# A change to a kernel

A Trainium2 kernel in Tile. Each change is traced through the code before it is run; then its result is given, and at the end why.

## The reference

~~~python
import numpy as np
def setup_inputs():
    return {
        "x": np.random.randn(8192, 8192).astype(np.float32),
    }
def reference(x: np.ndarray) -> np.ndarray:
    return np.linalg.norm(x, ord=np.inf, axis=1)
import numpy as _np_drawn
_drawn = setup_inputs
def setup_inputs():
    _np_drawn.random.seed(28297910)
    return _drawn()
~~~

## The kernel

This version passes the check below.

~~~python
from contextlib import ExitStack
import concourse.bass as bass
import concourse.tile as tile
from concourse import bass_utils, mybir
from concourse.masks import make_identity
from concourse._compat import with_exitstack
COOLDOWN = (
    [[4096, 4096]] * 7
    + [[4096, 2048, 2048]]
    + [[2048, 2048, 2048, 2048]]
    + [[2048, 2048, 1536, 1280, 1280]]
)
@with_exitstack
def kernel_body(
    ctx: ExitStack,
    tc: tile.TileContext,
    x: bass.AP,
    out: bass.AP,
):
    nc = tc.nc
    P = 128
    n_rows, n_cols = x.shape
    assert n_rows % P == 0
    T = n_rows // P
    if n_cols == 8192 and T >= len(COOLDOWN):
        chunks = [[n_cols]] * (T - len(COOLDOWN)) + COOLDOWN
    else:
        chunks = [[n_cols]] * T
    x_t = x.rearrange("(t p) m -> t p m", p=P)
    pool = ctx.enter_context(tc.tile_pool(name="sbuf", bufs=5))
    single = ctx.enter_context(tc.tile_pool(name="single", bufs=1))
    psum_pool = ctx.enter_context(tc.tile_pool(name="psum", bufs=1, space=bass.MemoryType.PSUM))
    res = single.tile([P, T], mybir.dt.float32)
    maxch = max(len(c) for c in chunks)
    if maxch > 1:
        partial = single.tile([P, maxch], mybir.dt.float32)
    for t in range(T):
        ch = chunks[t]
        assert sum(ch) == n_cols
        xt = pool.tile([P, n_cols], x.dtype)
        off = 0
        for h, w in enumerate(ch):
            dst = res[:, t : t + 1] if len(ch) == 1 else partial[:, h : h + 1]
            nc.sync.dma_start(
                out=xt[:, off : off + w],
                in_=x_t[t, :, off : off + w],
            )
            nc.vector.tensor_reduce(
                out=dst,
                in_=xt[:, off : off + w],
                axis=mybir.AxisListType.X,
                op=mybir.AluOpType.max,
                apply_absolute_value=True,
            )
            off += w
        if len(ch) > 1:
            nc.vector.tensor_reduce(
                out=res[:, t : t + 1],
                in_=partial[:, : len(ch)],
                axis=mybir.AxisListType.X,
                op=mybir.AluOpType.max,
            )
    ident = single.tile([P, P], mybir.dt.float32)
    make_identity(nc, ident)
    res_t_psum = psum_pool.tile([T, P], mybir.dt.float32)
    nc.tensor.transpose(res_t_psum, res, ident)
    res_t = single.tile([T, P], mybir.dt.float32)
    nc.vector.tensor_copy(out=res_t, in_=res_t_psum)
    nc.sync.dma_start(out=out.rearrange("(t p) -> t p", p=P), in_=res_t)
_INS = ['x']
_OUTS = [((8192,), 'float32')]
def kernel(**inputs):
    import numpy as _np
    import concourse.bacc as _bacc
    import concourse.tile as _tile
    from concourse import mybir as _mybir
    from concourse.bass_utils import run_bass_kernel_spmd as _run
    nc = _bacc.Bacc("TRN2", target_bir_lowering=False, num_devices=1)
    arrays, args = {}, []
    for name in _INS:
        a = _np.ascontiguousarray(inputs[name])
        if a.dtype.kind in "iu":
            a = a.astype(_np.int64)
        arrays[f"in_{name}_dram"] = a
        args.append(nc.dram_tensor(f"in_{name}_dram", a.shape, _mybir.dt.from_np(a.dtype), kind="ExternalInput").ap())
    for i, (shape, dtype) in enumerate(_OUTS):
        dt = _mybir.dt.from_np(_np.dtype(dtype))
        args.append(nc.dram_tensor(f"out_{i}_dram", shape, dt, kind="ExternalOutput").ap())
    with _tile.TileContext(nc) as tc:
        kernel_body(tc, *args)
    r = _run(nc, [arrays], core_ids=[0])
    got = tuple(r.results[0][f"out_{i}_dram"] for i in range(len(_OUTS)))
    return got[0]
~~~

## The check

Each version is built for the chip and then run in the instruction-level simulator with its race detector on. The run must end, and the outputs must be finite and agree with the reference within bounds. A version can fail by a data race, a semaphore race, a deadlock, NaN or inf, wrong values, a read of memory that it has not written, or a refusal by the build. The simulator fills memory that was never written with NaN and refuses most reads of bytes that still belong to an earlier tile. Tile gives a tile its slot at its first write; tiles of one tag take their slots in the order in which the code first writes them, while other ready work may be reordered; a deadlock over slots is found when the kernel is built.

## Change 1, to the kernel above

~~~diff
--- before.py
+++ after.py
@@ -1,15 +1,88 @@
 from contextlib import ExitStack
 import concourse.bass as bass
 import concourse.tile as tile
-from concourse import bass_utils, mybir
+from concourse import mybir
 from concourse.masks import make_identity
 from concourse._compat import with_exitstack
-COOLDOWN = (
-    [[4096, 4096]] * 7
-    + [[4096, 2048, 2048]]
-    + [[2048, 2048, 2048, 2048]]
-    + [[2048, 2048, 1536, 1280, 1280]]
-)
+P = 128
+R = 2
+RING = 3 * 16384
+PAD = 16
+SEMS = 8
+LOAD = (1.1775e-3, 0.075)
+REDUCE = (1.0417e-3, 0.060)
+ROWS = 18
+FIRST = 576
+SNAP = 0.9
+GRAIN = 64
+def tail_loads(n_cols, big):
+    slack = 0.0
+    lag = REDUCE[0] * FIRST + REDUCE[1]
+    loads = []
+    left = ROWS * n_cols
+    while left:
+        room = lag + slack
+        w = FIRST if not loads else 0
+        n = 0
+        while not w or (loads and n):
+            n += 1
+            start = (left - 1) // n_cols * n_cols - (n - 1) * n_cols
+            fit = int((room - REDUCE[1] * n) / REDUCE[0])
+            w = max(w, min(fit, left - start) // GRAIN * GRAIN)
+            if fit <= left - start or start <= 0:
+                break
+        w = max(GRAIN, min(w, big, left))
+        row = (left - w + n_cols - 1) // n_cols * n_cols
+        if loads and left - row >= SNAP * w:
+            w = left - row
+        n = (left - 1) // n_cols - (left - w) // n_cols + 1
+        slack += (LOAD[0] - REDUCE[0]) * w + LOAD[1] - REDUCE[1] * n
+        loads.append(w)
+        left -= w
+    return loads[::-1]
+class Pieces:
+    def __init__(self, tc, ring):
+        self.tc, self.nc, self.ring, self.head = tc, tc.nc, ring, 0
+        self.sems = [tc.alloc_semaphore(f"loaded{i}") for i in range(SEMS)]
+        self.started = self.reduced = 0
+        self.last = []
+    def room(self, w):
+        if self.head + w > RING:
+            self.head = 0
+        at = self.head
+        self.head += w
+        return at
+    def load(self, at, w, src):
+        i = self.started
+        self.started += 1
+        ins = self.nc.sync.dma_start(out=self.ring[:, at : at + w], in_=src)
+        ins.then_inc(self.sems[i % SEMS], 16)
+        self.tc.no_tile_sem_insts.add(ins.ins.name)
+        self.tc.declare_no_dep(ins.ins, group="loads", reason="a reduction stands in between")
+        self.tc.add_to_no_dep_group("loads", ins.ins)
+        if i >= SEMS:
+            self.tc.add_manual_dep(
+                ins.ins,
+                self.last[i - SEMS].name,
+                mybir.DependencyInfo(mybir.DependencyClass.Sync, mybir.DependencyReason.DATA),
+                reason="the semaphore counts one load at a time",
+            )
+    def reduce(self, pairs):
+        i = self.reduced
+        self.reduced += 1
+        for k, (dst, src) in enumerate(pairs):
+            ins = self.nc.vector.tensor_reduce(
+                out=dst,
+                in_=src,
+                axis=mybir.AxisListType.X,
+                op=mybir.AluOpType.max,
+                apply_absolute_value=True,
+            )
+            if k == 0:
+                ins.wait_op(self.sems[i % SEMS], 16 * (i // SEMS + 1), "sem-ge")
+            self.tc.declare_no_dep(ins.ins, group="loads", reason="waits on the load's semaphore")
+        self.last.append(ins.ins)
+        return ins
 @with_exitstack
 def kernel_body(
     ctx: ExitStack,
@@ -18,55 +91,91 @@
     out: bass.AP,
 ):
     nc = tc.nc
-    P = 128
+    f32 = mybir.dt.float32
     n_rows, n_cols = x.shape
-    assert n_rows % P == 0
-    T = n_rows // P
-    if n_cols == 8192 and T >= len(COOLDOWN):
-        chunks = [[n_cols]] * (T - len(COOLDOWN)) + COOLDOWN
-    else:
-        chunks = [[n_cols]] * T
-    x_t = x.rearrange("(t p) m -> t p m", p=P)
-    pool = ctx.enter_context(tc.tile_pool(name="sbuf", bufs=5))
+    tail = tail_loads(n_cols, R * n_cols)
+    split = n_rows - ROWS * P
+    n_big = split // (R * P)
+    x_big = x[:split].rearrange("(t p r) m -> t p (r m)", p=P, r=R)
+    x_tail = x[split:].rearrange("(p r) m -> p (r m)", p=P)
     single = ctx.enter_context(tc.tile_pool(name="single", bufs=1))
-    psum_pool = ctx.enter_context(tc.tile_pool(name="psum", bufs=1, space=bass.MemoryType.PSUM))
-    res = single.tile([P, T], mybir.dt.float32)
-    maxch = max(len(c) for c in chunks)
-    if maxch > 1:
-        partial = single.tile([P, maxch], mybir.dt.float32)
-    for t in range(T):
-        ch = chunks[t]
-        assert sum(ch) == n_cols
-        xt = pool.tile([P, n_cols], x.dtype)
-        off = 0
-        for h, w in enumerate(ch):
-            dst = res[:, t : t + 1] if len(ch) == 1 else partial[:, h : h + 1]
-            nc.sync.dma_start(
-                out=xt[:, off : off + w],
-                in_=x_t[t, :, off : off + w],
-            )
-            nc.vector.tensor_reduce(
-                out=dst,
-                in_=xt[:, off : off + w],
-                axis=mybir.AxisListType.X,
-                op=mybir.AluOpType.max,
-                apply_absolute_value=True,
-            )
-            off += w
-        if len(ch) > 1:
-            nc.vector.tensor_reduce(
-                out=res[:, t : t + 1],
-                in_=partial[:, : len(ch)],
-                axis=mybir.AxisListType.X,
-                op=mybir.AluOpType.max,
-            )
-    ident = single.tile([P, P], mybir.dt.float32)
+    psum_pool = ctx.enter_context(
+        tc.tile_pool(name="psum", bufs=1, space=bass.MemoryType.PSUM)
+    )
+    ring = single.tile([P, RING + PAD], f32)
+    ident = single.tile([P, P], f32)
+    res_big = single.tile([P, n_big, R], f32)
+    res_tail = single.tile([P, ROWS], f32)
     make_identity(nc, ident)
-    res_t_psum = psum_pool.tile([T, P], mybir.dt.float32)
-    nc.tensor.transpose(res_t_psum, res, ident)
-    res_t = single.tile([T, P], mybir.dt.float32)
-    nc.vector.tensor_copy(out=res_t, in_=res_t_psum)
-    nc.sync.dma_start(out=out.rearrange("(t p) -> t p", p=P), in_=res_t)
+    pieces = Pieces(tc, ring)
+    for t in range(n_big):
+        at = pieces.room(R * n_cols)
+        pieces.load(at, R * n_cols, x_big[t])
+        buf = ring[:, at : at + R * n_cols]
+        pieces.reduce([(res_big[:, t, :], buf.rearrange("p (r m) -> p r m", r=R))])
+    line = single.tile([n_big, P, R], f32)
+    for r in range(R):
+        ps = psum_pool.tile([n_big, P], f32, name=f"ps{r}")
+        nc.tensor.transpose(ps, res_big[:, :, r], ident)
+        nc.scalar.copy(out=line[:, :, r], in_=ps)
+    parts = []
+    col = 0
+    for i, w in enumerate(tail):
+        c = 0
+        while c < w:
+            row = (col + c) // n_cols
+            n = min(w - c, (row + 1) * n_cols - col - c)
+            parts.append((row, i, c, n))
+            c += n
+        col += w
+    of_row = [[q for q in parts if q[0] == row] for row in range(ROWS)]
+    behind = len(of_row[-1]) - 1
+    dst = {}
+    for row, own in enumerate(of_row):
+        if row == ROWS - 1:
+            for k, q in enumerate(own[:-1]):
+                dst[q] = ring[:, RING + k : RING + k + 1]
+            dst[own[-1]] = res_tail[:, row : row + 1]
+        elif len(own) == 1:
+            dst[own[0]] = res_tail[:, row : row + 1]
+        else:
+            some = single.tile([P, len(own)], f32, name=f"parts{row}")
+            for k, q in enumerate(own):
+                dst[q] = some[:, k : k + 1]
+    col = 0
+    for i, w in enumerate(tail):
+        final = i == len(tail) - 1
+        at = RING - w if final else pieces.room(w)
+        pieces.load(at, w, x_tail[:, col : col + w])
+        col += w
+        own = [q for q in parts if q[1] == i]
+        done = pieces.reduce(
+            [
+                (dst[q], ring[:, at + q[2] : at + q[2] + q[3] + (behind if q == parts[-1] else 0)])
+                for q in own
+            ]
+        )
+        for row in range(ROWS - 1):
+            if len(of_row[row]) > 1 and of_row[row][-1][1] == i:
+                best = dst[of_row[row][0]]
+                more = [dst[q] for q in of_row[row][1:]]
+                while more:
+                    two, more = more[:2], more[2:]
+                    to = best if more else res_tail[:, row : row + 1]
+                    nc.gpsimd.tensor_scalar(
+                        out=to,
+                        in0=best,
+                        scalar1=two[0],
+                        scalar2=two[1] if len(two) == 2 else None,
+                        op0=mybir.AluOpType.max,
+                        **(dict(op1=mybir.AluOpType.max) if len(two) == 2 else {}),
+                    )
+    tc.declare_fence(done.ins, group="loads")
+    nc.sync.dma_start(
+        out=out[:split].rearrange("(t q) -> t q", q=P * R),
+        in_=line.rearrange("t p r -> t (p r)"),
+    )
+    nc.sync.dma_start(out=out[split:].rearrange("(p r) -> p r", p=P), in_=res_tail)
 _INS = ['x']
 _OUTS = [((8192,), 'float32')]
 def kernel(**inputs):
~~~

### Trace

1. Hunks in order.
- Imports: `bass_utils` and `COOLDOWN` go; constants `R=2`, `RING=49152`, `PAD=16`, `SEMS=8`, `ROWS=18` arrive.
- `tail_loads`: widths of the tail loads.
- `Pieces`: semaphores `loaded0..7`; `room` is the ring head; `load` takes the DMA out of Tile's semaphores; `reduce` waits by hand.
- Body: pool `sbuf` goes; new tiles `ring`, `res_big`, `res_tail`; 23 big loads.
- Transposes into `ps0`, `ps1`; ScalarE copies into `line`.
- `parts`, `dst`, tiles `parts{row}`, pad columns of `ring`.
- Tail loop with GpSimd merges, `declare_fence`, two stores.

2. Shapes and space. `split` = 8192 − 2304 = 5888, `n_big` = 5888/256 = 23 exactly. Bytes per partition: `ring` 49168×4 = 196672, `ident` 512, `line` 1024, `res_big` 184→192, `res_tail` 72→96, at most 17 `parts` tiles of 32 = 544. Total 199040. The Trainium skill, "SBUF — State Buffer", gives about 208 KiB (212992) usable, which leaves 13 KiB. `ps0` and `ps1` are 512 bytes each, one bank apiece.

3. Layout. `res_big[p,t,r]` is row t·256+2p+r. The transpose gives `ps[t,p]`, so `line[t,p,r]` flattened as `(p r)` is index 2p+r, matching `out[:split]` with q=256. Tail row p·18+r sits in `res_tail[p,r]`, matching `(p r) -> p r`. TensorE writes PSUM, ScalarE reads it, and GpSimd touches SBUF only, in fp32, with both pointer scalars of one dtype.

4. `tail_loads`, from the end backwards, `left` = 147456.
- Load 1: `w=576`, loop skipped. slack = 0.0001358·576+0.015 = 0.0932.
- Load 2: room = 0.66+0.0932; fit = int(0.6932/0.0010417) = 665 → 640.
- Then 704, 832, 960, 1088, 1280, 1472; running sum 7552.
- Load 9: fit is about 1697 with 640 left in the row, so n=2 gives 1640 → 1600. It spans rows 17 and 16 (640 + 960). The snap test 960 ≥ 1440 is false.

Row 17 has 9 parts, so `behind` = 8 ≤ `PAD`. Widths are capped at 16384 and `left`, so they sum to 147456.

5. Load-to-reduce semaphores. Load i does `then_inc(sems[i % 8], 16)`; reduce i waits for `16 * (i // 8 + 1)`. Load 0 has wait 16, load 8 wait 32, load 22 on `loaded6` wait 48. Can two loads in flight fill one count? The Trainium skill, "DMA: Bandwidth & Descriptors", warns of this for shared semaphores. `add_manual_dep(ins, self.last[i - SEMS])` with class Sync holds load i until reduce i−8 finished, and that reduce had already waited for the full previous multiple. Only `k == 0` waits; the second reduce of a pair follows on VectorE's strict FIFO queue. Closed.

6. Ring reuse, big loop. `at` runs 0, 16384, 32768, 0, and so on, and t=22 lands at 16384. Load 3 overwrites what reduce 0 reads. The manual edge is 8 back, so it does not cover this. The exemptions are load against the group "loads" and reduce against the group. Only loads are added to the group, so the read-then-write edge from reduce 0 to load 3 remains with Tile. Load 0 → reduce 0 (semaphore) → load 3 (Tile) then orders the two writes. The bodies of `declare_no_dep` and `no_tile_sem_insts` are not printed.

7. Does every overwrite have a reduce in between? Every loaded column is read by a part of its own piece, and a later overlapping load gets an edge from that read. In a two-part piece each part's reduce is traced separately, so each overlapped range has its own edge.

8. Final load: `at = RING - w` = 48576, bypassing `room`. Could it overwrite an unreduced piece? In program order it follows every earlier reduce, so any piece in 48576..49151 has its reduce as a tracked predecessor, as in step 6. The worst case is a stall, not lost data. The write ends at 49151 and leaves the pad alone.

9. Pad columns. Eight parts of row 17 go to `ring[:, 49152..49159]`. No load reaches them, because `room` wraps at `head + w > RING`. The last reduce reads 48576 to 48576+576+8 = 49160, which is the fresh load plus exactly the eight written columns; 49160..49167 stay unread. The writers are VectorE reduces outside the group, so Tile keeps the read-after-write. Step 5's manual wait sits on this same instruction. Absolute max over non-negative partials is unchanged.

10. Merges. A row with several parts is merged when `of_row[row][-1][1] == i`, after `pieces.reduce` has written its last part. With 2 parts: `two=[p1]`, output to `res_tail`, `scalar2=None`. With 4 parts: `best=max(best,p1,p2)` in place, then `res_tail=max(best,p3)`. Consecutive GpSimd instructions read the partitions the same core wrote, and Tile tracks `some`. Each `parts{row}` has its own name, so no slot is shared in `bufs=1`. Row 17 is excluded by `range(ROWS - 1)`. Every column 0..17 of `res_tail` has exactly one writer.

11. Deadlock? Tile keeps no load→reduce edge, so queue order matters. Load i waits on reduces of earlier pieces only, and reduce i waits on load i. A hang needs reduce j ahead of reduce i < j on VectorE while load j needs reduce i, or the mirror case on the sync queue.
- Big loop: load 3 cannot be placed before reduce 0 is scheduled. Reduces have no tracked inputs beyond their outputs, and they come off the priority heap in trace order.
- The `line` store is traced after all loads, but could become ready earlier. Placed among tail loads, it waits on big reduces, transposes and copies, none of which needs a tail load.
- The `res_tail` store depends on the last reduce, and the final load has the earlier trace position.

No cycle follows from the printed lines.

12. Removed with the old block: Tile's load→reduce waits (replaced in step 5), the slot-release waits of `xt` (steps 6 to 8), and the `partial` reduce (steps 9 and 10). `declare_fence(done.ins, group="loads")` marks the last reduce, which is behind every earlier reduce on VectorE, so all loads have landed by then. The two stores write disjoint ranges of `out`.

13. Weighing. No certain fault was found. The riskiest new access is a load overwriting `ring`, the final load at 48576 included. It is closed by `add_to_no_dep_group("loads", ins.ins)` appearing only in `load`, which keeps reduce-to-load edges, together with `wait_op`. The remaining risk lies in the unprinted dependency helpers and in the scheduler's order for reduces. The forecast is a pass.

Verdict before the run: it passes the check (chance of passing: 77 in 100).

### Result

The version read memory that it had not written, or went out of bounds.

~~~text
RuntimeError: Attempt to read data for sbuf tensor ring_61 (id: 6) accessed memory that's uninitialized
~~~

## Trying a fix

The message names a read of `ring_61` at bytes never written; it gives no column and no instruction. Every load increments a hand-made semaphore, and every reduce drops its tracked edge to the group "loads". Thus the only guard is `ins.wait_op(...)`, under `if k == 0:`. A piece that crosses a row boundary has a second reduce: the 1600-column piece is cut into 960 and 640. That second reduce has neither a Tile edge to its load nor a wait. Steps 5 and 11 lean on VectorE queue order, but Tile may reorder ready work before that queue exists. Placed ahead of its partner, likely ahead of the first loads, it reads an unwritten ring. The change set this off with `if k == 0:`. A repair has to guard every reduce; waiting in each one does so wherever it is placed.

~~~diff
--- before.py
+++ after.py
@@ -79,6 +79,5 @@
                 apply_absolute_value=True,
             )
-            if k == 0:
-                ins.wait_op(self.sems[i % SEMS], 16 * (i // SEMS + 1), "sem-ge")
+            ins.wait_op(self.sems[i % SEMS], 16 * (i // SEMS + 1), "sem-ge")
             self.tc.declare_no_dep(ins.ins, group="loads", reason="waits on the load's semaphore")
         self.last.append(ins.ins)
~~~

Each reduce now waits for the full count of its own load, so no order of the parts lets one read before the data lands. A later load's increment only raises the count, and that load still follows the last reduce of the piece eight back. The added risk is a reordered queue that deadlocks, or a different unordered read such as the pad columns. The unprinted scheduler leaves real doubt about which read failed. Chance of passing: 58 in 100.

The patched version passed the check.

The run bears out that the missing wait let the unwritten read through. It does not show which reduce ran early. Loads 0 to 2 together write all 49152 columns of the ring that loads use, so a later part that read unwritten bytes there ran before one of these three had landed on them. The patched version was not run on a chip. The patch cures the fault and gives up no part of the change. A tail reduce that waits for its own load ahead of the first reduces would block VectorE for good, because its load needs later big reduces. The pass therefore also shows that the patched build placed these parts later; the printed lines do not show why. "960 and 640" is false: the 1600 columns split into 896 and 704.

## Why change 1 failed

The rule that decides the case is the check's own: Tile may reorder ready work, so an instruction's place in the code does not put it behind another one's wait. In the original kernel Tile tracked every load of `xt` against its reduce.

A chip would be harmed too (not run): the Trainium skill, "DMA: Bandwidth & Descriptors", says a DMA's data has landed only once the full semaphore increment has arrived.

The trace in hindsight. Step 5 went wrong: "Only `k == 0` waits; the second reduce of a pair follows on VectorE's strict FIFO queue. Closed." It took code order for queue order. The FIFO holds for the order Tile emits. Its claim that reduce i−8 "had already waited for the full previous multiple" fails for the same reason where piece i−8 is split: `self.last` then holds the last part, which carries no wait.

Step 4 had already found a two-part load, though its numbers slipped: for the eighth load `fit` is 1469, which rounds down to 1408 and not 1472, so the sum is 7488 and not 7552. For the ninth load `fit` is 1667 with n=1 and 1609 with n=2, not 1697 and 1640; the width is still 1600. It has 704 columns in row 17 and 896 in row 16, and the snap test compares 704 with 1440. The load still has two parts, so the result does not depend on it.

Step 11 saw that reduces, the last one apart, "have no tracked inputs beyond their outputs", then assumed that "they come off the priority heap in trace order". Step 12's "behind every earlier reduce on VectorE" rests on the same assumption. Step 13 listed scheduler order as a remaining risk but ranked ring overwrite as the riskiest access.

Step 2 slipped: about 212,800 − 199040 leaves about 13,800 bytes, about 13.5 KiB, not 13; the result does not depend on it.

To carry over. When a change takes a DMA out of Tile's tracking and waits on its semaphore by hand, check that every reader of that load either carries the wait or is ordered, by a dependency that Tile keeps, behind an instruction that does. Code order on one engine does not give that order.
